# A change to a kernel

A Trainium2 kernel in raw Bass. Each change is traced through the code before it is run; then its result is given, and at the end why.

## The inputs

From the reference program:

~~~python
D_MODEL = 1024
BATCH = 1
SEQ = 256
DEPTH = 1
RET_HEADS = 4
RET_QK_DIM = 128
RET_V_DIM = 256
RET_CHUNK = 128
RET_QK_W = RET_HEADS * RET_QK_DIM
RET_V_W = RET_HEADS * RET_V_DIM
NA_HEADS = 8
NA_HEAD_DIM = 64
NA_W = NA_HEADS * NA_HEAD_DIM
GRID_W = 64
NA_WIN_ROWS = 8
NA_WIN_COLS = 16
NA_Q_BLOCK_COLS = 16
NA_K_BLOCK_COLS = 32
NA_REL_ROWS = 2 * NA_WIN_ROWS - 1
NA_REL_COLS = 2 * NA_WIN_COLS - 1
D_FF = 2816
RMS_EPS = 1e-6
ROPE_BASE = 10000.0
NEG_INF = -1e30
MIX_SPLITS = (RET_QK_W, RET_QK_W, RET_V_W, RET_V_W, NA_W, NA_W, NA_W, D_MODEL, D_MODEL)
MIX_IN_W = sum(MIX_SPLITS)
DEPTH_2 = 2
N_MIXERS = 2
N_MOBA_LAYERS = (DEPTH_2 + 1) // 2
N_DIFF_LAYERS = DEPTH_2 // 2
MOBA_HEAD_DIM = 64
MOBA_HEADS = D_MODEL // MOBA_HEAD_DIM
MOBA_BLOCK = 256
MOBA_TOPK = 3
MOBA_Q_CHUNK = 16
DIFF_HEAD_DIM = 64
DIFF_HEADS = D_MODEL // (2 * DIFF_HEAD_DIM)
DIFF_Q_BLOCK = 128
D_FF_2 = 4 * D_MODEL
ROPE_THETA = 500000.0
MOBA_ROT = MOBA_HEAD_DIM // 4
LN_EPS = 1e-5
def setup_inputs(seed=0):
    out = dict(first_inputs(seed))
    for name, value in second_inputs(seed + 1).items():
        if name != "x":
            out[name + "_2"] = value
    return out
def setup_inputs(seed=0):
    import zlib
    import numpy as np
    out = dict(_drawn_inputs(seed))
    spreads = {}
    factors = {'na_rel_bias': 8.0,
     'ffn2_post_norm': 3.357,
     'diff_lam_q1_2': 5.783,
     'diff_lam_k1_2': 4.168,
     'diff_lam_k2_2': 3.695,
     'diff_subln_g_2': 8.0}
    for name, (base, spread) in spreads.items():
        noise = np.random.default_rng([zlib.crc32(name.encode()), seed]).standard_normal(out[name].shape)
        drawn = base * np.exp(spread * noise) if base else spread * noise
        out[name] = __import__('jax').numpy.asarray(drawn.astype(out[name].dtype))
    for name, factor in factors.items():
        out[name] = (out[name] * factor).astype(out[name].dtype)
    return out
~~~

## The kernel

This version passes the check below. Parts that the changes do not touch are left out, as marked.

~~~python
from contextlib import ExitStack
import math
import numpy as np
import concourse.bass as bass
from concourse import mybir
ALU = mybir.AluOpType
ACT = mybir.ActivationFunctionType
AX = mybir.AxisListType
F32 = mybir.dt.float32
F32R = mybir.dt.float32r
U32 = mybir.dt.uint32
I32 = mybir.dt.int32
P = 128
SEQ = 256
NT = SEQ // P
D = 1024
KD = D // P
BANK = 512
D_FF = 2816
FF_B = 256
N_FF = D_FF // FF_B
# ... lines 22 to 27 stand in the diff
LEAD = 3
RET_H, RET_DK, RET_DV = 4, 128, 256
NA_H, NA_D = 8, 64
# ... lines 31 to 45 left out
QKV_BLOCKS = [("q", 0), ("k", 0), ("v", 0), ("q", 1), ("k", 1), ("v", 1)]
# ... lines 47 to 50 left out
U_MOBA = U_FFN2 + 3 * N_FF
U_MLP1 = U_MOBA + 2 * len(QKV_BLOCKS) + 4
U_DIFF = U_MLP1 + 4 * N_MLP
U_MLP2 = U_DIFF + 2 * len(QKV_BLOCKS) + 4
# ... lines 55 to 61 stand in the diff
LAST_UNIT = {S_FFN1: U_MIX - 1, S_MIX: U_FFN2 - 1, S_FFN2: U_MOBA - 1, S_MOBA: U_MLP1 - 1, S_MLP1: U_DIFF - 1,
             S_DIFF: U_MLP2 - 1, S_MLP2: N_UNITS - 1}
CH_NA, CH_RET, CH_MERGED, CH_MOBA_O, CH_DIFF_O = 0, 4, 12, 20, 28
RMS_STAGES, LN_STAGES = (S_FFN1, S_MIX, S_FFN2), (S_MOBA, S_MLP1, S_DIFF)
BY_UNIT = (S_MIX, S_MOBA, S_DIFF)
ROOTED = (S_MOBA, S_MLP1, S_DIFF, S_MLP2)
PARTS_BEFORE = {S_FFN1: 0, S_MIX: 3, S_FFN2: 5, S_MOBA: 8, S_MLP1: 10, S_DIFF: 13, S_MLP2: 15}
OUT_BANK = {S_FFN1: 0, S_MIX: 4, S_FFN2: 0, S_MOBA: 4, S_MLP1: 0, S_DIFF: 4, S_MLP2: 0}
# ... lines 70 to 77 left out
def by_pairs(b, t, h):
    return h == 0 and (1 <= b and t == 0 or b > S_MOBA)
def pair_no(b, t):
    return b if b <= S_MOBA else 2 * b + t - S_MOBA - 1
# ... lines 82 to 88 left out
             (12, ["S6"], ["O4", "W5"])]
MOBA_SLOTS = ATTENTION + [(13, ["S7", "O5", "W6"], ["O6"]), (14, [], [])]
DIFF_SLOTS = ATTENTION + [(13, ["S7"], ["O5", "W6", "O6"]), (14, [], [])]
# ... lines 92 to 99 stand in the diff
    return 32 * (u // RING + 1)
class Steps:
    def __init__(self, sem):
        self.sem, self.n = sem, 0
# ... lines 104 to 108 left out
def two_blocks_kernel(nc, d, out):
    with ExitStack() as ctx:
        def sb(name, shape, dt=F32):
            return ctx.enter_context(nc.sbuf_tensor(name, shape, dt))
        def sem(name):
            return ctx.enter_context(nc.semaphore(name))
        def at(name, shape, offset):
            return nc.alloc_sbuf_tensor_at(name, shape, F32R, offset=offset)
        w_base = (nc.sbuf_base + 31) // 32 * 32
        w_raw = sb("w_raw", [P, RING, UNIT])
# ... lines 119 to 126 stand in the diff
        piece_acc = sb("piece_acc", [P, 2, BANK])
        piece_sums = sb("piece_sums", [P, 16 * N_PIECE])
        area_base = (nc.sbuf_base + 31) // 32 * 32
        area = sb("area", [P, 13824])
        hT2_hi = at("hT2_hi", [P, 4, SEQ], area_base + 4 * 8192)
        hT2_lo = at("hT2_lo", [P, 4, SEQ], area_base + 4 * 9216)
# ... lines 133 to 141 left out
        c_act = sb("c_act", [P, KD])
        aff_a = sb("aff_a", [P, 4, KD])
        aff_b = sb("aff_b", [P, 4, KD])
# ... lines 145 to 166 left out
        ps = ctx.enter_context(nc.psum_tensor("ps", [P, 8 * BANK], F32))
        def bank(b, n=1):
            return ps[:, b * BANK:(b + n) * BANK]
        def part(off, n, t=None):
            v = area[:, off:off + n]
            return v if t is None else v.rearrange("p (t n) -> p t n", t=t)
        act_s = part(0, NT * MLP_B, NT)
        hid = part(1024, NT * MLP_B, NT)
        zt = part(2048, NT * D, NT)
# ... lines 176 to 192 left out
        q2T = [part(0, 1024, 4), part(1024, 1024, 4)]
        k2T = [part(2048, 1024, 4), part(3072, 1024, 4)]
        v2 = part(4096, 2048, NT)
        stage2 = [part(6144, 1024, NT), part(7168, 1024, NT)]
        o2 = part(8192, 2048, NT)
        probs = [part(10240, 768), part(11008, 768)]
        moba_probsT = part(11776, 768)
        probs_w, diff_probsT = part(11776, 384), part(12160, 384)
        rope2_t = [part(12544 + 128 * i, 128, NT) for i in range(4)]
        causal = part(13056, 3 * P)
        rot2 = part(13440, 4 * 8 * ROT).rearrange("p (c t n) -> p c t n", c=2, t=NT)
        vec_rows, later_rows, adab_rows = area[0:32, 0:P], area[0:64, 4608:4608 + P], area[0:96, 4608 + P:4608 + 2 * P]
        rel = area[0:REL_USED * NA_H, 11264 - P:11264]
        mod_rows = piece_acc[0:96, 0, 0:P]
# ... lines 207 to 212 stand in the diff
        row_ffn = part(12288, D)
        lam_in, lam_prod = part(4096, 4 * HD, 4), part(4096 + 4 * HD, HD)
        ada_mlp = part(4096, 2 * UNIT)
        squares_of = aux[:, 3584:4096].rearrange("p (t n) -> p t n", t=NT)
        quarter_f32 = [aux[:, 3072:3584], aux[:, 3584:4096]]
        sq_dump = part(0, 4 * BANK, 4)
        w_landed = [sem(f"w_landed{i}") for i in range(RING)]
# ... lines 220 to 225 stand in the diff
        x_quarter, z_quarter = sem("x_quarter"), sem("z_quarter")
        xT_done, xT_out, xT_lo_done = sem("xT_done"), sem("xT_out"), sem("xT_lo_done")
# ... lines 228 to 259 left out
        def wait_part(eng, s, t, n):
            if (t, n) == (1, 1):
                eng.wait_ge(w_used, LAST_UNIT[s] + 1)
            elif (t, n) == (1, 0) and s in BY_UNIT:
                eng.wait_ge(w_used, LAST_UNIT[s])
# ... lines 265 to 273 left out
        def _(sp):
            def slot_free(u):
                if u >= RING:
                    sp.wait_ge(w_used, u + 1 - RING)
            def unit(u, src, k):
                slot_free(u)
                dst = w_raw[:, ring_slot(u), :].rearrange("p (k n) -> p k n", k=k)
                sp.dma_start(dst, src).then_inc(w_landed[ring_slot(u)], 32)
            def swiglu_in(u, w, i, half):
                slot_free(u)
                dst = w_raw[:, ring_slot(u), :].rearrange("p (k g f) -> p k g f", k=4, g=2)
                for g in range(2):
                    src = w[:, 4 * half:4 * half + 4, g, i * FF_B:(i + 1) * FF_B]
                    sp.dma_start(dst[:, :, g, :], src).then_inc(w_landed[ring_slot(u)], 16)
            def swiglu(u0, w_in, w_out):
                w_in = w_in.rearrange("(k p) (g f) -> p k g f", p=P, g=2)
                w_out = w_out.rearrange("(b k p) n -> p b k n", p=P, k=2)
                def out_unit(u, i):
# ... lines 292 to 294 left out
                    sp.dma_start(dst, src).then_inc(w_landed[ring_slot(u)], 32)
                def step(u, i):
                    swiglu_in(u, w_in, i + 1, 0)
                    swiglu_in(u + 1, w_in, i + 1, 1)
                    out_unit(u + 2, i)
# ... lines 300 to 302 left out
                for i in range(N_FF - 3):
                    step(u0 + 2 + 3 * i, i)
# ... lines 305 to 309 left out
            def mlp(u0, layer):
                w_up = d["mlp_w_up_2"][layer].rearrange("(k p) f -> p k f", p=P)
# ... lines 312 to 331 stand in the diff
                w_in = w_in.rearrange("(k p) n -> p k n", p=P)
                w_out = w_out.rearrange("(k p) n -> p k n", p=P)
# ... lines 334 to 379 left out
        def _(pe):
# ... lines 381 to 384 left out
            def in_unit(u, lhs, c0, banks, first, last, ch=None, part=False, tiles=range(NT)):
                pe.wait_ge(w_lo, u + 1)
                rhi = hi_w[:, ring_slot(u), :].rearrange("p (k n) -> p k n", k=4)
                rlo = lo_w[:, ring_slot(u), :].rearrange("p (k n) -> p k n", k=4)
                for t in tiles:
                    for k in range(4):
                        c = c0 + k
                        if t == 0 and ch is not None:
                            pe.wait_ge(ch_lo, ch + c + 1)
                        mm = three(bank(banks[t]), lhs[0][:, c, tile(t)], lhs[1][:, c, tile(t)], rhi[:, k, :],
                                   rlo[:, k, :], first and k == 0, last and k == 3)
                    if t == NT - 1:
                        mm.then_inc(w_used, 1)
                    elif part:
                        mm.then_inc(part_done, 1)
            def down_part(u, h, c0, t, n, first, last):
                rhi = hi_w[:, ring_slot(u), :].rearrange("p (k n) -> p k n", k=2)
                rlo = lo_w[:, ring_slot(u), :].rearrange("p (k n) -> p k n", k=2)
                for k in range(2):
                    mm = three(bank(2 * t + n), h[0][:, h[2] + c0 + k, tile(t)], h[1][:, h[2] + c0 + k, tile(t)],
                               rhi[:, k, half_cols(n)], rlo[:, k, half_cols(n)], first and k == 0, last and k == 1)
                return mm
            def down_unit(u, h, c0, first):
                pe.wait_ge(w_lo, u + 1)
                for t in range(NT):
# ... lines 410 to 419 stand in the diff
                if src is x:
                    order = [(unit, n) for unit in rest for n in range(2)]
                else:
# ... lines 423 to 429 stand in the diff
                for u, h, c0, b in units:
                    mm = down_part(u, h, c0, 1, 0, False, u == units[-1][0])
                mm.then_inc(part_done, 1)
                for i, (u, h, c0, b) in enumerate(units):
                    down_part(u, h, c0, 1, 1, False, u == units[-1][0]).then_inc(w_used, 1)
                    if src is x and i < 2:
                        x_quarter_T(s + 1, 0, i, src)
                    if src is zt and i >= 1:
                        x_quarter_T(s + 1, 0, i - 1, src)
            def x_quarter_T(b, t, h, src):
# ... lines 440 to 443 left out
                else:
                    pe.wait_ge(z_quarter, quarter(b - 1 - S_MOBA, t, h))
                for c in range(4):
                    off = quarter_bank(b, t, h) * BANK + c * P
                    mm = pe.transpose(ps[:, off:off + P], src[:, t, (4 * h + c) * P:(4 * h + c + 1) * P], ident[:, :])
                mm.then_inc(xT_done, 1)
            def entry_unit(u, b, t, block, half, between=None):
                if u == 0:
                    pe.wait_ge(first_lo, 1)
                else:
                    pe.wait_ge(w_lo, u + 1)
# ... lines 455 to 460 left out
                for k in range(4):
                    if u == 0 and k == 2:
                        pe.wait_ge(w_lo, 1)
# ... lines 464 to 467 left out
                    mm = three(bank(4 + 2 * block + t), xT_hi[:, 4 * half + k, tile(t)], xT_lo[:, 4 * half + k, tile(t)],
                               rhi[:, k, :], rlo[:, k, :], half == 0 and k == 0, half == 1 and k == 3)
                if t == NT - 1:
                    mm.then_inc(w_used, 1)
# ... lines 472 to 482 left out
            def transposes(src, col0, n, off0):
                for c in range(n):
                    for t in range(NT):
                        off = off0 + c * SEQ + t * P
                        mm = pe.transpose(ps[:, off:off + P], src[:, t, col0 + c * P:col0 + (c + 1) * P], ident[:, :])
# ... lines 488 to 491 left out
            def hidden_T(b, i, chunks):
                pe.wait_ge(hid_done, b + 1)
                transposes(hid, 0, chunks, (4 + 2 * (i % 2)) * BANK).then_inc(hidT, 1)
            def pair_free(b):
                pe.wait_ge(hidT_hi, b - 1)
                pe.wait_ge(hidT_lo, b - 1)
# ... lines 498 to 506 left out
            xT = (xT_hi, xT_lo)
            hT = (hT_hi, hT_lo)
            def swiglu(s, u0, b0, src, sums=None):
                def gate_up(u, b, i, half, busy=True):
                    if half == 0 and busy:
                        pair_free(b)
                    pair = 4 + 2 * (i % 2)
# ... lines 514 to 516 left out
                hidden_T(b0, 0, 2)
                gate_up(u0 + 3, b0 + 1, 1, 1)
                pe.wait_ge(hidT_lo, b0 + 1)
                down_unit(u0 + 4, ffn_hT[0], 0, True)
                for i in range(1, N_FF - 3):
                    u, b = u0 + 2 + 3 * i, b0 + i
                    gate_up(u, b + 1, i + 1, 0)
                    hidden_T(b, i, 2)
                    gate_up(u + 1, b + 1, i + 1, 1)
                    pe.wait_ge(hidT_lo, b + 1)
                    down_unit(u + 2, ffn_hT[i % 3], 0, False)
                for i in (N_FF - 3, N_FF - 2):
                    u, b = u0 + 2 * i + 10, b0 + i
                    gate_up(u, b + 1, i + 1, 0)
                    hidden_T(b, i, 2)
                    gate_up(u + 1, b + 1, i + 1, 1)
                if sums is not None:
# ... lines 534 to 560 stand in the diff
                pair = 4 + 2 * (b % 2)
                in_unit(u0 + 2 * b + half, xT, 4 * half, [pair, pair + 1], half == 0, half == 1, tiles=tiles)
            pe.wait_ge(ld_ident, 16)
# ... lines 564 to 574 left out
            def ret_scores(h):
# ... lines 576 to 578 left out
                for m in range(NT):
                    off = (h % 2) * BANK + m * SEQ
                    mm = pe.matmul(ps[:, off:off + SEQ], kT[:, h, m * P:(m + 1) * P], qT[:, h, :],
                                   start=True, stop=True)
                mm.then_inc(ret_s, 1)
            def ret_outputs(h):
# ... lines 585 to 589 left out
                for t in range(NT):
                    for m in range(NT):
                        off = (2 + h % 2) * BANK + t * RET_DV
                        mm = pe.matmul(ps[:, off:off + RET_DV],
                                       ret_probs[h % 2][:, m * SEQ + t * P:m * SEQ + (t + 1) * P],
                                       v_nat[:, m, h * RET_DV:(h + 1) * RET_DV], start=m == 0, stop=m == NT - 1)
                mm.then_inc(ret_y, 1)
            def na_scores_of(pair):
                pe.wait_ge(headT_out, 4)
                pe.wait_ge(ret_p, RET_H)
                if pair >= 1:
                    pe.wait_ge(at_m, 2 * pair)
                for e in range(2):
                    row = slice(NA_D * e, NA_D * e + NA_D)
                    for t in range(NT):
                        off = e * BANK + t * SEQ
                        mm = pe.matmul(ps[:, off:off + SEQ], nqT[row, pair, t * P:(t + 1) * P], nkT[row, pair, :],
                                       start=True, stop=True)
                mm.then_inc(at_s, 2)
            def na_weights_T(h):
# ... lines 610 to 613 left out
                for m in range(NT):
                    for t in range(NT):
                        off = 2 * BANK + m * SEQ + t * P
                        src = na_probs[h % 2][:, t * SEQ + m * P:t * SEQ + (m + 1) * P]
                        mm = pe.transpose(ps[:, off:off + P], src, ident[:, :])
                mm.then_inc(at_t, 1)
            def na_outputs(h):
# ... lines 621 to 624 left out
                for t in range(NT):
                    for m in range(NT):
                        off = 3 * BANK + t * NA_D
                        mm = pe.matmul(ps[:, off:off + NA_D],
                                       na_probsT[h % 2][:, m * SEQ + t * P:m * SEQ + (t + 1) * P],
                                       nv[:, m, h * NA_D:(h + 1) * NA_D], start=m == 0, stop=m == NT - 1)
                mm.then_inc(at_o, 1)
# ... lines 632 to 664 left out
            for n in range(2):
# ... lines 666 to 669 left out
                pair = 6 - 2 * n
                in_unit(u + n, hT, 0, [pair, pair + 1], True, True)
            pe.wait_ge(ch_lo, CH_RET + KD)
# ... lines 673 to 691 left out
            def attention(s, u0, pb, hb, ab, ch_o, diff):
# ... lines 693 to 699 left out
                def scores(c):
# ... lines 701 to 703 left out
                    for e in range(2):
# ... lines 705 to 707 left out
                        mm = pe.matmul(ps[:, e * BANK + P:e * BANK + 3 * P], q2T[half][row, j, P:SEQ],
                                       k2T[half][row, j, :], start=True, stop=True)
                    mm.then_inc(at_s, 1)
                def weights_T(c):
# ... lines 712 to 719 left out
                    for j in range(n):
                        off = 2 * BANK + j * P
                        mm = pe.transpose(ps[:, off:off + P], src[:, j * P:(j + 1) * P], ident[:, :])
                    mm.then_inc(at_t, 1)
                def outputs(c):
# ... lines 725 to 729 left out
                    for e in range(n_e):
# ... lines 731 to 736 left out
                        mm = pe.matmul(ps[:, off + width:off + 2 * width], pT[:, 2 * P:3 * P], v2[:, 1, col],
                                       start=False, stop=True)
                    mm.then_inc(at_o, 1)
                def outputs_T(pair):
                    pe.wait_ge(at_out, ab + 2 * pair + 2)
                    if diff:
                        pe.wait_ge(at_norm, NORMED[pair])
# ... lines 744 to 755 left out
                def busy(b, n):
# ... lines 757 to 759 left out
                def last_quarter(n, t, c):
# ... lines 761 to 763 left out
                    for k in range(c, c + 2):
                        if t == 0:
                            pe.wait_ge(ch_lo, ch_o + 4 + k + 1)
                        mm = three(bank(4 + n + 2 * t), xT_hi[:, 4 + k, tile(t)], xT_lo[:, 4 + k, tile(t)],
# ... lines 768 to 771 left out
                for slot, between, events in DIFF_SLOTS if diff else MOBA_SLOTS:
# ... lines 773 to 786 left out
                    elif slot == 14:
# ... lines 788 to 796 left out
                        pe.wait_ge(w_lo, u0 + 15)
                        last_quarter(0, 0, 0)
                        outputs_T(3)
                        pe.wait_ge(w_lo, u0 + 16)
# ... lines 801 to 803 left out
                        for n in range(2):
                            last_quarter(n, 1, 0)
                            last_quarter(n, 1, 2).then_inc(w_used, 1)
                        for h in range(2):
                            x_quarter_T(s + 1, 0, h, zt)
# ... lines 809 to 813 left out
                        else:
                            quadrant_sums(PIECES_A, N_PIECE - PIECES_A, 3)
# ... lines 816 to 824 stand in the diff
                if u >= N_UNITS:
                    return
                act.wait_ge(w_landed[ring_slot(u)], landed(u))
                act.activation(hi_w[:, ring_slot(u), :], w_raw[:, ring_slot(u), :], ACT.Copy).then_inc(w_hi, 1)
            def chunk_his(first, n, off, dst, dst0, scale=None):
                for k in range(n):
                    act.wait_ge(chunksT, first + (k | 1) + 1)
                    src = ps[:, off(k):off(k) + SEQ]
                    act.activation(dst[:, dst0 + k, :], src, ACT.Copy,
                                   scale=1.0 if scale is None else scale[:, k:k + 1]).then_inc(ch_act, 1)
# ... lines 835 to 853 left out
            def normalise(s, t):
                act.wait_ge(shift_done, 2 * (s - S_MOBA) + t + 1)
# ... lines 856 to 862 left out
            def x_squares(s, t):
                if s >= 0:
                    act.wait_ge(x_quarter, quarter(s, t, 1))
                act.activation(zt[:, t, :], x[:, t, :], ACT.Square, accum_out=sq_x[:, t:t + 1]).then_inc(xsq_done, 1)
# ... lines 867 to 898 left out
            def swiglu(u0, b0, n, between=None):
                def activation(b, i):
                    act.wait_ge(w_used, u0 + 2 if i == 0 else u0 + 3 * i + 1 + (i == N_FF - 1) * -1)
                    if i >= 1:
                        act.wait_ge(hid_done, b)
                    for t in range(NT):
                        pair = 4 + 2 * (i % 2)
                        ins = act.activation(act_s[:, t, 0:FF_B], ps[:, (pair + t) * BANK:(pair + t) * BANK + FF_B],
                                             ACT.Silu, scale=rstd_x[:, t:t + 1])
                    ins.then_inc(act_done, 1)
                def hidden_hi(b, i):
                    act.wait_ge(hidT, b + 1)
                    off = (4 + 2 * (i % 2)) * BANK
                    hi, _, c0 = ffn_hT[i % 3]
                    act.activation(hi[:, c0:c0 + 2, :], ps[:, off:off + 2 * SEQ].rearrange("p (c n) -> p c n", c=2),
                                   ACT.Copy).then_inc(hidT_hi, 1)
                split_hi(u0 + LEAD + 1)
                act.wait_ge(rstd_x_done, n)
                activation(b0, 0)
                for i in range(N_FF - 2):
                    u, b = u0 + 2 + 3 * i, b0 + i
                    split_hi(u + LEAD)
                    hidden_hi(b, i)
                    split_hi(u + LEAD + 1)
                    activation(b + 1, i + 1)
                    split_hi(u + LEAD + 2)
                    if i == 3 and between is not None:
                        between()
                next_unit = u0 + 3 * N_FF
                split_hi(next_unit - 1)
                hidden_hi(b0 + N_FF - 2, N_FF - 2)
                activation(b0 + N_FF - 1, N_FF - 1)
# ... lines 931 to 937 stand in the diff
                        act.wait_ge(hid_done, b)
                    pair = 4 + 2 * (i % 2)
                    act.activation(act_s, bank(pair, 2).rearrange("p (t n) -> p t n", t=NT), ACT.Relu)\
                       .then_inc(act_done, 1)
                def hidden_hi(b, i):
                    act.wait_ge(hidT, b + 1)
                    pair = 4 + 2 * (i % 2)
# ... lines 945 to 964 stand in the diff
                vector(vec_rows[col:col + KD, :], d[name].rearrange("o (k p) -> (o k) p", p=P))
            act.wait_ge(table_zero, 2)
            act.activation(table_in[:, 1:2], table_in[:, 0:1], ACT.Copy)
            act.wait_ge(vec_out, 1)
            f1 = vec_cols[:, C_F1:C_F1 + KD]
            quarter_out(0, 0, 0, f1)
            act.wait_ge(first_landed, 32)
            act.activation(hi_w[:, 0, 0:UNIT // 2], w_raw[:, 0, 0:UNIT // 2], ACT.Copy).then_inc(first_hi, 1)
            act.wait_ge(w_landed[0], 32)
            act.activation(hi_w[:, 0, UNIT // 2:UNIT], w_raw[:, 0, UNIT // 2:UNIT], ACT.Copy).then_inc(w_hi, 1)
            quarter_out(0, 1, 0, f1)
            quarter_out(0, 0, 1, f1)
            split_hi(1)
            quarter_out(0, 1, 1, f1)
            for u in range(2, AHEAD):
                split_hi(u)
            for t in range(NT):
                x_squares(-1, t)
            act.activation(c_act[:, :], vec_cols[:, C_C:C_C + KD], ACT.Silu).then_inc(c_done, 1)
            swiglu(U_FFN1, B_FFN1, 1, small_vectors)
            after_rms(S_FFN1, U_MIX, vec_cols[:, C_MIX:C_MIX + KD])
            def mix_out(b):
                name, j = MIX_BLOCKS[b]
                act.wait_ge(w_used, U_MIX + 2 * b + 2)
# ... lines 989 to 1007 left out
            for slot in range(2 * N_MIX):
                if slot % 2 == 0 and slot >= 2:
                    mix_out(slot // 2 - 1)
                if 0 <= slot - 16 < NA_H:
# ... lines 1012 to 1015 left out
                    act.activation(na_probsT[h % 2], bank(2), ACT.Copy).then_inc(at_p, 1)
# ... lines 1017 to 1057 left out
            def attention(u0, pb, hb, ab, ch_o, diff):
                def project_out(b):
                    name, j = QKV_BLOCKS[b]
                    n = 2 * j + (name == "k")
                    act.wait_ge(w_used, u0 + 2 * b + 2)
# ... lines 1063 to 1068 left out
                def weights_out(c):
# ... lines 1070 to 1073 left out
                    act.activation(dst[:, 0:n], ps[:, 2 * BANK:2 * BANK + n], ACT.Copy).then_inc(at_p, 1)
# ... lines 1075 to 1095 left out
                def modulation_rows(n):
                    act.wait_ge(mod_T, n + 1)
                    rows, off = (32, 3 * BANK + SEQ) if n else (64, 3 * BANK)
                    act.activation(mod_rows[0:rows, :], ps[0:rows, off:off + P], ACT.Copy).then_inc(mod_row, 1)
# ... lines 1100 to 1144 left out
                if diff:
# ... lines 1146 to 1153 left out
                    split_hi(u0 + 18)
                else:
                    split_hi(u0 + 18)
                    pair_his(2)
                    weights_out(7)
                    pair_his(3)
# ... lines 1160 to 1170 stand in the diff
            act.activation(z, z, ACT.Identity, scale=rstd[:, 0:1], bias=shift[:, 0:1]).then_inc(side_normed, 1)
            root_of(S_MLP2, 1)
        @block.vector
        def _(vec):
# ... lines 1175 to 1178 left out
            def split_lo(u):
                if u >= N_UNITS:
                    return
                vec.wait_ge(w_hi, u + 1)
                vec.tensor_tensor(lo_w[:, ring_slot(u), :], w_raw[:, ring_slot(u), :], hi_w[:, ring_slot(u), :].bitcast(F32),
                                  ALU.subtract).then_inc(w_lo, 1)
            def chunk_los(first, n, off, hi, lo, dst0, scale=None):
# ... lines 1186 to 1195 left out
            def quarter_split(b, t, h):
                src = quarter_f32[quarter_buffer(b, t, h)].rearrange("p (c n) -> p c n", c=4)
                hi, lo = xT_hi[:, 4 * h:4 * h + 4, tile(t)], xT_lo[:, 4 * h:4 * h + 4, tile(t)]
                if by_pairs(b, t, h):
# ... lines 1200 to 1203 left out
                    hi, lo, src = hi[:, 2:4, :], lo[:, 2:4, :], src[:, 2:4, :]
                vec.wait_ge(xT_out, entry_quarter(b, t, h))
                then(vec.tensor_copy(hi, src))
                vec.tensor_tensor(lo, src, hi.bitcast(F32), ALU.subtract).then_inc(xT_lo_done, 1)
# ... lines 1208 to 1267 left out
            def ln_gated(s, t, h):
                wait_part(vec, s, t, h)
                if (t, h) == (0, 0):
                    vec.wait_ge(ld_row, 16 * 3 * (s - S_MOBA + 2))
# ... lines 1272 to 1322 left out
            def x_update(s, t):
                vec.wait_ge(z_quarter, quarter(s - S_MOBA, t, 1))
                then(vec.tensor_tensor(x[:, t, :], zt[:, t, :], row_g, ALU.mult))
                vec.tensor_tensor(x[:, t, :], x[:, t, :], row_b, ALU.add).then_inc(x_new, 1)
# ... lines 1327 to 1346 left out
            def hidden_lo(b, i, chunks, h):
                hi, lo, c0 = h
                vec.wait_ge(hidT_hi, b + 1)
                src = ps[:, (4 + 2 * (i % 2)) * BANK:(4 + 2 * (i % 2)) * BANK + chunks * SEQ]
                vec.tensor_tensor(lo[:, c0:c0 + chunks, :], src.rearrange("p (c n) -> p c n", c=chunks),
                                  hi[:, c0:c0 + chunks, :].bitcast(F32), ALU.subtract).then_inc(hidT_lo, 1)
            def piece_half(p, half, buf):
                vec.wait_ge(mod_landed[half], 16 * p + 16)
                acc = piece_acc[:, 0, :]
                for k in range(4):
# ... lines 1357 to 1362 left out
                    else:
                        vec.wait_ge(mod_step, KD * p + c)
# ... lines 1365 to 1367 left out
            def piece_fold(p):
                vec.wait_ge(mod_step, KD * p + KD)
# ... lines 1370 to 1379 left out
            def swiglu(u0, b0, first, p0, n_pieces, between=None, sums=None):
                def product(b, i):
                    vec.wait_ge(act_done, b + 1)
                    if i >= 1:
                        vec.wait_ge(hidT, b)
                    for t in range(NT):
                        off = (4 + 2 * (i % 2) + t) * BANK + FF_B
                        ins = vec.scalar_tensor_tensor(out=hid[:, t, 0:FF_B], in0=ps[:, off:off + FF_B],
                                                       scalar=rstd_x[:, t:t + 1], in1=act_s[:, t, 0:FF_B],
                                                       op0=ALU.mult, op1=ALU.mult)
                    ins.then_inc(hid_done, 1)
                split_lo(u0 + LEAD + 1)
                product(b0, 0)
                for i in range(N_FF - 2):
# ... lines 1394 to 1401 left out
                    split_lo(u + LEAD + 1)
                    product(b + 1, i + 1)
                    if piece is not None:
                        piece_fold(piece)
                    split_lo(u + LEAD + 2)
                    if i == 3 and between is not None:
                        between()
                next_unit = u0 + 3 * N_FF
                split_lo(next_unit - 1)
                hidden_lo(b0 + N_FF - 2, N_FF - 2, 2, ffn_hT[(N_FF - 2) % 3])
                product(b0 + N_FF - 1, N_FF - 1)
                if sums is not None:
                    sums()
                hidden_lo(b0 + N_FF - 1, N_FF - 1, 2, ffn_hT[(N_FF - 1) % 3])
                split_lo(next_unit)
                split_lo(next_unit + 1)
            def modulation_half(p0, q):
# ... lines 1419 to 1451 stand in the diff
                for g in (1, 4):
                    then(vec.tensor_scalar(mods[:, 0, g:g + 2, :], mods[:, 0, g:g + 2, :], 1.0, None, ALU.add))
                then(vec.tensor_scalar(mods[:, 1, 1, :], mods[:, 1, 1, :], 1.0, None, ALU.add))
# ... lines 1455 to 1463 left out
            def mod_affine(j):
                layer, g = (0, 3) if j == 1 else (1, 3 * (j - 2))
                mods = mod_cols[:, :].rearrange("p (l g k) -> p l g k", l=2, g=6)
                ln_g = vec_cols[:, C_LNG:C_LNG + 4 * KD].rearrange("p (j k) -> p j k", k=KD)
                ln_b = vec_cols[:, C_LNB:C_LNB + 4 * KD].rearrange("p (j k) -> p j k", k=KD)
# ... lines 1469 to 1506 left out
            vec.tensor_tensor(lo_w[:, 0, 0:UNIT // 2], w_raw[:, 0, 0:UNIT // 2], hi_w[:, 0, 0:UNIT // 2].bitcast(F32),
                              ALU.subtract).then_inc(first_lo, 1)
            vec.wait_ge(w_hi, 1)
            vec.tensor_tensor(lo_w[:, 0, UNIT // 2:UNIT], w_raw[:, 0, UNIT // 2:UNIT],
                              hi_w[:, 0, UNIT // 2:UNIT].bitcast(F32), ALU.subtract).then_inc(w_lo, 1)
# ... lines 1512 to 1603 left out
            def both(first):
                return bank(first, 2).rearrange("p (t n) -> p t n", t=NT)
            u = U_MIX + 2 * N_MIX
            cols = [slice(0, BANK), slice(BANK, 2 * BANK)]
            chunk_los(CH_RET, KD, lambda k: k * SEQ, xT_hi, xT_lo, 0)
            split_lo(u + AHEAD)
            for n in range(2):
                vec.wait_ge(w_used, u + n + 1)
# ... lines 1612 to 1616 left out
            def merge(n):
                vec.wait_ge(w_used, u + 4 + 2 * n)
# ... lines 1619 to 1633 left out
            def attention(u0, pb, hb, ab, ch_o, diff):
# ... lines 1635 to 1650 left out
                def heads_out(n):
                    vec.wait_ge(headT, hb + n + 1)
                    dst = [q2T[0], k2T[0], q2T[1], k2T[1]][n]
                    vec.tensor_copy(dst, bank(0, 2).rearrange("p (c n) -> p c n", c=4)).then_inc(headT_out, 1)
# ... lines 1655 to 1785 left out
                if diff:
# ... lines 1787 to 1798 left out
                    split_lo(u0 + 18)
                else:
                    outputs(6)
                    pair_los(2)
                    split_lo(u0 + 18)
                    outputs(7)
# ... lines 1805 to 1815 stand in the diff
            def vector(dst, src):
                pool.dma_start(dst, src).then_inc(ld_vec2, 16)
# ... lines 1818 to 1823 left out
            def modulation(p0, n, buf):
                for p in range(p0, p0 + n):
                    layer, i = p // (N_PIECE // 2), p % (N_PIECE // 2)
                    for half in range(2):
                        if p >= 1:
                            pool.wait_ge(mod_step, KD * (p - 1) + 4 * half + 4)
# ... lines 1830 to 1832 left out
            pool.wait_ge(w_lo, AHEAD)
# ... lines 1834 to 1843 left out
            pool.wait_ge(w_lo, RING + 1)
# ... lines 1845 to 1869 left out
            pool.wait_ge(mod_step, KD * PIECES[0])
# ... lines 1871 to 1903 left out
            pool.wait_ge(ld_row, 16 * 3 * (S_MLP2 - S_MOBA + 2))
# ... lines 1905 to 1941 left out
    return run(nc, [arrays], core_ids=[0]).results[0]["out_0"]
~~~

## The check

Each version is built for the chip and then run in the instruction-level simulator with its race detector on. The run must end, and the outputs must be finite and agree with the reference within bounds. A version can fail by a data race, a semaphore race, a deadlock, NaN or inf, wrong values, a read of memory that it has not written, or a refusal by the build. The simulator fills memory that was never written with NaN and refuses most reads of bytes that still belong to an earlier tile.

## Change 1, to the kernel above

~~~diff
--- before.py
+++ after.py
@@ -22,6 +22,9 @@
 D_MLP = 4096
 MLP_B = 512
 N_MLP = D_MLP // MLP_B
+N_NAT = 2
+TURN_B = 256
+N_TURN = (D_MLP - N_NAT * MLP_B) // TURN_B
 UNIT = 2048
 RING = 6
 AHEAD = 4
@@ -55,7 +58,8 @@
 N_UNITS = U_MLP2 + 4 * N_MLP
 B_FFN1, B_FFN2 = 0, N_FF
 B_MLP1 = 2 * N_FF
-B_MLP2 = B_MLP1 + N_MLP
+B_MLP2 = B_MLP1 + N_NAT
+T_MLP1, T_MLP2 = 0, N_TURN
 PB_MIX, PB_MOBA = 0, N_MIX
 PB_DIFF = N_MIX + len(QKV_BLOCKS)
 S_FFN1, S_MIX, S_FFN2, S_MOBA, S_MLP1, S_DIFF, S_MLP2 = range(7)
@@ -92,8 +96,12 @@
 PAIR_BANK, NORMED = (4, 5, 0, 1), (1, 2, 3, 4)
 N_PIECE = 24
 PIECES = (8, 9, 7)
-MLP_HALVES = (0, 2, 4, 7, 9, 11, 14, 14)
+MLP_HALVES = (0, 1, 2) + tuple(3 + n // 2 + (n > 16) for n in range(22))
 PIECES_A = 16
+def turned_up(j):
+    return 4 * N_NAT - 2 + 2 * j - (j == N_TURN - 1)
+def turned_down(j):
+    return 4 * N_MLP - N_TURN + j if j >= N_TURN - 4 else 4 * N_NAT + 3 + 2 * j
 def ring_slot(u):
     return u % RING
 def landed(u):
@@ -119,8 +127,8 @@
         lo_w = at("lo_w", [P, RING, UNIT], w_base)
         hi_w = sb("hi_w", [P, RING, UNIT], F32R)
         x = sb("x", [P, NT, D])
-        xT_hi = sb("xT_hi", [P, KD, SEQ], F32R)
-        xT_lo = sb("xT_lo", [P, KD, SEQ], F32R)
+        xT_both = sb("xT", [P, KD, 2, SEQ], F32R)
+        xT_hi, xT_lo = xT_both[:, :, 0, :], xT_both[:, :, 1, :]
         hT_hi = sb("hT_hi", [P, 4, SEQ], F32R)
         hT_lo = sb("hT_lo", [P, 4, SEQ], F32R)
         aux = sb("aux", [P, 4096])
@@ -207,6 +215,8 @@
         row_a, row_g, row_b = (aux[:, i * D:(i + 1) * D] for i in range(3))
         ffn_hT = [(hT_hi, hT_lo, 0), (hT_hi, hT_lo, 2), (hT2_hi, hT2_lo, 0)]
         mlp_hT = [(hT_hi, hT_lo, 0), (hT2_hi, hT2_lo, 0)]
+        turned_hT = [(hT_hi, hT_lo, 0), (hT_hi, hT_lo, 2), (hT2_hi, hT2_lo, 0), (hT2_hi, hT2_lo, 2)]
+        turned_lo, turned_sum, turned_sq = part(0, 512, 2), part(512, 512, 2), part(1024, 512, 2)
         relu_t = [aux[:, 1024 + 512 * i:1536 + 512 * i] for i in range(2)]
         rot1 = aux[:, 2048:2304].rearrange("p (c t n) -> p c t n", c=2, t=NT)
         rope1_t = [aux[:, 2304 + 256 * i:2560 + 256 * i] for i in range(4)]
@@ -220,6 +230,8 @@
         w_hi, w_lo, w_used = sem("w_hi"), sem("w_lo"), sem("w_used")
         act_done, hid_done = sem("act_done"), sem("hid_done")
         hidT, hidT_hi, hidT_lo = sem("hidT"), sem("hidT_hi"), sem("hidT_lo")
+        up_low, up_sum, up_sq = sem("up_low"), sem("up_sum"), sem("up_squared")
+        turned_hi_done, turned_lo_done = sem("turned_hi"), sem("turned_lo")
         part_done = sem("part_done")
         sq_done = sem("sq_done")
         shift_done = sem("shift_done")
@@ -312,20 +324,26 @@
                 w_dn = d["mlp_w_down_2"][layer].rearrange("(b k p) n -> p b k n", p=P, k=2)
                 def up(u, i, half):
                     unit(u, w_up[:, 4 * half:4 * half + 4, i * MLP_B:(i + 1) * MLP_B], 4)
-                def down(u, i, half):
-                    src = w_dn[:, 2 * i + half:2 * i + half + 1, :, :].rearrange("p b k n -> p (b k) n")
-                    unit(u, src, 2)
-                def step(u, i):
-                    up(u, i + 1, 0)
-                    up(u + 1, i + 1, 1)
-                    down(u + 2, i, 0)
-                    down(u + 3, i, 1)
-                up(u0, 0, 0)
-                up(u0 + 1, 0, 1)
-                for i in range(N_MLP - 1):
-                    step(u0 + 2 + 4 * i, i)
+                def up_turned(j):
+                    c = N_NAT * MLP_B + j * TURN_B
+                    unit(u0 + turned_up(j), w_up[:, :, c:c + TURN_B], KD)
+                def down(u, b):
+                    unit(u, w_dn[:, b:b + 1, :, :].rearrange("p b k n -> p (b k) n"), 2)
+                for i in range(N_NAT):
+                    for half in range(2):
+                        up(u0 + 2 * i + half, i, half)
                 for half in range(2):
-                    down(u0 + 4 * N_MLP - 2 + half, N_MLP - 1, half)
+                    down(u0 + 4 + half, half)
+                for j in range(2):
+                    up_turned(j)
+                    down(u0 + 7 + 2 * j, 2 + j)
+                for j in range(2, N_TURN - 2):
+                    up_turned(j)
+                    down(u0 + turned_down(j - 2), 4 + j - 2)
+                up_turned(N_TURN - 2)
+                up_turned(N_TURN - 1)
+                for j in range(N_TURN - 4, N_TURN):
+                    down(u0 + turned_down(j), 4 + j)
             def square(u, w, n, half):
                 unit(u, w[:, 4 * half:4 * half + 4, n * BANK:(n + 1) * BANK], 4)
             def qkv_out(u0, w_in, w_out):
@@ -410,10 +428,10 @@
                     for n in range(2):
                         mm = down_part(u, h, c0, t, n, first, False)
                 mm.then_inc(w_used, 1)
-            def down_tail(s, units, last_T, src):
+            def down_tail(s, units, last_T, src, lo_done=hidT_lo):
                 (u, h, c0, b), rest = units[0], units[1:]
                 pe.wait_ge(w_lo, u + 1)
-                pe.wait_ge(hidT_lo, b + 1)
+                pe.wait_ge(lo_done, b + 1)
                 for n in range(2):
                     down_part(u, h, c0, 0, n, False, False)
                 last_T()
@@ -423,7 +441,7 @@
                     order = [(unit, n) for n in range(2) for unit in rest]
                 for (u, h, c0, b), n in order:
                     pe.wait_ge(w_lo, u + 1)
-                    pe.wait_ge(hidT_lo, b + 1)
+                    pe.wait_ge(lo_done, b + 1)
                     mm = down_part(u, h, c0, 0, n, False, u == units[-1][0])
                     if u == units[-1][0]:
                         mm.then_inc(part_done, 1)
@@ -534,27 +552,48 @@
                     quadrant_sums(*sums, 7)
                 down_tail(s, [(u0 + 2 * N_FF + i, ffn_hT[i % 3], 0, b0 + i) for i in range(N_FF - 3, N_FF)],
                           lambda: hidden_T(b0 + N_FF - 1, N_FF - 1, 2), x)
-            def mlp(s, u0, b0):
-                def up(u, b, i, half, busy=True):
-                    if half == 0 and busy:
-                        pair_free(b)
-                    pair = 4 + 2 * (i % 2)
-                    in_unit(u, xT, 4 * half, [pair, pair + 1], half == 0, half == 1)
+            def mlp(s, u0, b0, t0):
+                def up_turned(j):
+                    u, pair = u0 + turned_up(j), 4 + 2 * (j % 2)
+                    if j < 2:
+                        pe.wait_ge(hidT_lo, b0 + j + 1)
+                    else:
+                        pe.wait_ge(up_sum, t0 + j - 1)
+                    pe.wait_ge(w_lo, u + 1)
+                    whi = hi_w[:, ring_slot(u), :].rearrange("p (k f) -> p k f", k=KD)
+                    wlo = lo_w[:, ring_slot(u), :].rearrange("p (k f) -> p k f", k=KD)
+                    for f in range(2):
+                        dst, cols = bank(pair + f), slice(f * P, (f + 1) * P)
+                        for k in range(KD):
+                            both = xT_both[:, k, :, :].rearrange("p s n -> p (s n)")
+                            if k > 0:
+                                pe.matmul(dst[:, 0:SEQ], wlo[:, k, cols], xT_hi[:, k, :], start=False, stop=False)
+                            mm = pe.matmul(dst, whi[:, k, cols], both, start=k == 0, stop=k == KD - 1)
+                            if k == 0:
+                                pe.matmul(dst[:, 0:SEQ], wlo[:, k, cols], xT_hi[:, k, :], start=False, stop=False)
+                    mm.then_inc(w_used, 1)
+                def down_turned(j):
+                    pe.wait_ge(turned_lo_done, t0 + j + 1)
+                    down_unit(u0 + turned_down(j), turned_hT[j % 4], 0, False)
                 entry(u0, s, zt)
-                for i in range(N_MLP - 1):
-                    u, b = u0 + 2 + 4 * i, b0 + i
-                    if i >= 1:
-                        up(u, b + 1, i + 1, 0)
-                    hidden_T(b, i, 4)
-                    up(u + 1, b + 1, i + 1, 1)
-                    pe.wait_ge(hidT_lo, b + 1)
-                    down_unit(u + 2, mlp_hT[i % 2], 0, i == 0)
-                    if i < N_MLP - 2:
-                        down_unit(u + 3, mlp_hT[i % 2], 2, False)
-                hidden_T(b0 + N_MLP - 1, N_MLP - 1, 4)
-                tail = [(N_MLP - 2, 1), (N_MLP - 1, 0), (N_MLP - 1, 1)]
-                down_tail(s, [(u0 + 4 * i + 4 + half - (i == N_MLP - 1) * 2, mlp_hT[i % 2], 2 * half, b0 + i) for i, half in tail],
-                          lambda: None, None if s == S_MLP2 else zt)
+                hidden_T(b0, 0, 4)
+                in_unit(u0 + 3, xT, 4, [6, 7], False, True)
+                for half in range(2):
+                    pe.wait_ge(hidT_lo, b0 + 1)
+                    down_unit(u0 + 4 + half, mlp_hT[0], 2 * half, half == 0)
+                hidden_T(b0 + 1, 1, 4)
+                for j in range(2):
+                    up_turned(j)
+                    pe.wait_ge(hidT_lo, b0 + 2)
+                    down_unit(u0 + 7 + 2 * j, mlp_hT[1], 2 * j, False)
+                for j in range(2, N_TURN - 2):
+                    up_turned(j)
+                    down_turned(j - 2)
+                up_turned(N_TURN - 2)
+                up_turned(N_TURN - 1)
+                down_turned(N_TURN - 4)
+                down_tail(s, [(u0 + turned_down(j), turned_hT[j % 4], 0, t0 + j) for j in range(N_TURN - 3, N_TURN)],
+                          lambda: None, None if s == S_MLP2 else zt, turned_lo_done)
             def proj(u0, pb, b, half, tiles=range(NT)):
                 if b >= 2 and half == 0 and 0 in tiles:
                     pe.wait_ge(proj_out, pb + b - 1)
@@ -816,9 +855,9 @@
                     if slot == 5 and diff:
                         modulation_rows_2()
             attention(S_MOBA, U_MOBA, PB_MOBA, 4, NA_H, CH_MOBA_O, False)
-            mlp(S_MLP1, U_MLP1, B_MLP1)
+            mlp(S_MLP1, U_MLP1, B_MLP1, T_MLP1)
             attention(S_DIFF, U_DIFF, PB_DIFF, 8, NA_H + 8, CH_DIFF_O, True)
-            mlp(S_MLP2, U_MLP2, B_MLP2)
+            mlp(S_MLP2, U_MLP2, B_MLP2, T_MLP2)
         @block.scalar
         def _(act):
             def split_hi(u):
@@ -931,7 +970,7 @@
                 hidden_hi(b0 + N_FF - 1, N_FF - 1)
                 split_hi(next_unit)
                 split_hi(next_unit + 1)
-            def mlp(u0, b0):
+            def mlp(u0, b0, t0):
                 def activation(b, i):
                     act.wait_ge(w_used, u0 + 2 if i == 0 else u0 + 4 * i)
                     if i >= 1:
@@ -945,20 +984,38 @@
                     hi, _, c0 = mlp_hT[i % 2]
                     act.activation(hi[:, c0:c0 + 4, :], bank(pair, 2).rearrange("p (c n) -> p c n", c=4),
                                    ACT.Copy).then_inc(hidT_hi, 1)
-                split_hi(u0 + LEAD + 1)
+                def low_part(j):
+                    act.wait_ge(w_used, u0 + turned_up(j) + 1)
+                    if j >= 1:
+                        act.wait_ge(up_sum, t0 + j)
+                    pair = bank(4 + 2 * (j % 2), 2).rearrange("p (f s n) -> p f s n", f=2, s=2)
+                    act.activation(turned_lo, pair[:, :, 1, :], ACT.Copy).then_inc(up_low, 1)
+                def turned_hi(j):
+                    act.wait_ge(up_sq, t0 + j + 1)
+                    hi, _, c0 = turned_hT[j % 4]
+                    act.activation(hi[:, c0:c0 + 2, :], turned_sq, ACT.Copy).then_inc(turned_hi_done, 1)
+                split_hi(u0 + 4)
                 activation(b0, 0)
-                for i in range(N_MLP - 1):
-                    u, b = u0 + 2 + 4 * i, b0 + i
-                    split_hi(u + LEAD)
-                    hidden_hi(b, i)
-                    split_hi(u + LEAD + 1)
-                    activation(b + 1, i + 1)
-                    split_hi(u + LEAD + 2)
-                    split_hi(u + LEAD + 3)
-                hidden_hi(b0 + N_MLP - 1, N_MLP - 1)
+                split_hi(u0 + 5)
+                hidden_hi(b0, 0)
+                split_hi(u0 + 6)
+                activation(b0 + 1, 1)
+                for u in range(7, 10):
+                    split_hi(u0 + u)
+                hidden_hi(b0 + 1, 1)
+                for j in range(N_TURN - 1):
+                    low_part(j)
+                    split_hi(u0 + 10 + 2 * j)
+                    turned_hi(j)
+                    if j < N_TURN - 2:
+                        split_hi(u0 + 11 + 2 * j)
+                low_part(N_TURN - 1)
+                split_hi(u0 + 31)
+                turned_hi(N_TURN - 1)
+                split_hi(u0 + 32)
                 if u0 == U_MLP1:
-                    split_hi(u0 + 4 * N_MLP + 1)
-                    split_hi(u0 + 4 * N_MLP + 2)
+                    split_hi(u0 + 33)
+                    split_hi(u0 + 34)
             def vector(dst, src):
                 act.dma_start(dst, src).then_inc(ld_vec, 16)
             for col, name in ((C_F1, "ffn1_pre_norm"), (C_MIX, "mix_pre_norm"), (C_F2, "ffn2_pre_norm"), (C_C, "c_2")):
@@ -1160,11 +1217,11 @@
                     act.activation(table_in[:, 2:3], table_in[:, 0:1], ACT.Sqrt)
             attention(U_MOBA, PB_MOBA, 4, NA_H, CH_MOBA_O, False)
             after_ln(S_MOBA, U_MLP1)
-            mlp(U_MLP1, B_MLP1)
+            mlp(U_MLP1, B_MLP1, T_MLP1)
             after_ln(S_MLP1, U_DIFF)
             attention(U_DIFF, PB_DIFF, 8, NA_H + 8, CH_DIFF_O, True)
             after_ln(S_DIFF, U_MLP2)
-            mlp(U_MLP2, B_MLP2)
+            mlp(U_MLP2, B_MLP2, T_MLP2)
             root_of(S_MLP2, 0)
             act.wait_ge(shift_done, NT * (S_MLP2 - S_MOBA) + 1)
             z = zt[:, 0, half_cols(1)]
@@ -1419,33 +1476,56 @@
                 piece_half(p0 + q // 2, q % 2, ada_mlp)
                 if q % 2 == 1:
                     piece_fold(p0 + q // 2)
-            def mlp(u0, b0, s_before, p0=None):
+            def mlp(u0, b0, t0, s_before, p0=None):
                 def product(b, i):
                     vec.wait_ge(act_done, b + 1)
                     if i >= 1:
                         vec.wait_ge(hidT, b)
                     vec.tensor_tensor(hid, act_s, act_s, ALU.mult).then_inc(hid_done, 1)
-                split_lo(u0 + LEAD + 1)
+                def turned_square(j):
+                    pair = bank(4 + 2 * (j % 2), 2).rearrange("p (f s n) -> p f s n", f=2, s=2)
+                    vec.wait_ge(up_low, t0 + j + 1)
+                    vec.tensor_tensor(turned_sum, pair[:, :, 0, :], turned_lo, ALU.add).then_inc(up_sum, 1)
+                    vec.wait_ge(up_sum, t0 + j + 1)
+                    vec.scalar_tensor_tensor(out=turned_sq, in0=turned_sum, scalar=0.0, in1=turned_sum, op0=ALU.max,
+                                             op1=ALU.mult).then_inc(up_sq, 1)
+                def turned_low(j):
+                    hi, lo, c0 = turned_hT[j % 4]
+                    vec.wait_ge(turned_hi_done, t0 + j + 1)
+                    vec.tensor_tensor(lo[:, c0:c0 + 2, :], turned_sq, hi[:, c0:c0 + 2, :].bitcast(F32), ALU.subtract)\
+                       .then_inc(turned_lo_done, 1)
+                def modulations(i):
+                    if p0 is not None:
+                        for q in range(MLP_HALVES[i], MLP_HALVES[i + 1]):
+                            modulation_half(p0, q)
+                split_lo(u0 + 4)
                 product(b0, 0)
-                for i in range(N_MLP - 1):
-                    u, b = u0 + 2 + 4 * i, b0 + i
-                    halves = [] if p0 is None else list(range(MLP_HALVES[i], MLP_HALVES[i + 1]))
-                    split_lo(u + LEAD)
-                    hidden_lo(b, i, 4, mlp_hT[i % 2])
-                    for q in halves[:1]:
-                        modulation_half(p0, q)
-                    split_lo(u + LEAD + 1)
-                    product(b + 1, i + 1)
-                    split_lo(u + LEAD + 2)
-                    for q in halves[1:]:
-                        modulation_half(p0, q)
-                    if i == 1:
-                        for t in range(NT):
-                            x_update(s_before, t)
-                    split_lo(u + LEAD + 3)
-                hidden_lo(b0 + N_MLP - 1, N_MLP - 1, 4, mlp_hT[(N_MLP - 1) % 2])
+                split_lo(u0 + 5)
+                hidden_lo(b0, 0, 4, mlp_hT[0])
+                modulations(0)
+                split_lo(u0 + 6)
+                product(b0 + 1, 1)
+                split_lo(u0 + 7)
+                modulations(1)
+                for u in range(8, 10):
+                    split_lo(u0 + u)
+                hidden_lo(b0 + 1, 1, 4, mlp_hT[1])
+                for j in range(N_TURN - 1):
+                    turned_square(j)
+                    split_lo(u0 + 10 + 2 * j)
+                    if j < 2:
+                        x_update(s_before, j)
+                    modulations(2 * j + 2)
+                    turned_low(j)
+                    if j < N_TURN - 2:
+                        split_lo(u0 + 11 + 2 * j)
+                        modulations(2 * j + 3)
+                turned_square(N_TURN - 1)
+                split_lo(u0 + 31)
+                turned_low(N_TURN - 1)
+                split_lo(u0 + 32)
                 if u0 == U_MLP1:
-                    split_lo(u0 + 4 * N_MLP + 1)
+                    split_lo(u0 + 33)
             def first_modulation():
                 mod_columns(1, 7, 0, 64)
                 mods = mod_cols[:, :].rearrange("p (l g k) -> p l g k", l=2, g=6)
@@ -1805,11 +1885,11 @@
                     pair_los(3)
             attention(U_MOBA, PB_MOBA, 4, NA_H, CH_MOBA_O, False)
             after_ln(S_MOBA, U_MLP1)
-            mlp(U_MLP1, B_MLP1, S_MOBA, PIECES[0] + PIECES[1])
+            mlp(U_MLP1, B_MLP1, T_MLP1, S_MOBA, PIECES[0] + PIECES[1])
             after_ln(S_MLP1, U_DIFF)
             attention(U_DIFF, PB_DIFF, 8, NA_H + 8, CH_DIFF_O, True)
             after_ln(S_DIFF, U_MLP2)
-            mlp(U_MLP2, B_MLP2, S_DIFF)
+            mlp(U_MLP2, B_MLP2, T_MLP2, S_DIFF)
             finish()
         @block.gpsimd
         def _(pool):
~~~

### Trace

1. Hunks in order.
   - Constants: `N_NAT = 2`, `TURN_B = 256`, so `N_TURN = (4096-1024)//256 = 12`.
   - `B_MLP2` becomes `B_MLP1 + 2`; `T_MLP1, T_MLP2 = 0, 12`; `MLP_HALVES` gets new values; `turned_up` and `turned_down` are new.
   - `xT_hi`/`xT_lo` become views of one `xT_both`.
   - `turned_hT` lies over hT and hT2; `turned_lo`, `turned_sum`, `turned_sq` lie in area 0:1536.
   - Five semaphores are added.
   - The SP unit order, `down_tail`'s `lo_done`, and `mlp` on PE, ACT and vector are rewritten.
   - The calls pass T_*.

2. Unit numbering. `turned_up(j)` is 6+2j with 11 corrected to 27: 6, 8, 10, ..., 26, 27. `turned_down(j)` is 11+2j for j<8 (11..25), then 20+j (28..31). SP issues 0-3, 4, 5, 6, 7, 8, 9, then 10, 11, ..., 24, 25, 26, 27, 28-31: 32 units in ascending order. PE: entry consumes 0-2 (the old loop skipped `up` at i=0), `in_unit(u0 + 3)`, 4, 5, 6, 7, 8, 9, pairs up to 24, 25, then 26, 27, `down_turned(8)`=28, tail 29-31. Landing slots and `w_used` counts therefore stay aligned.

3. Shapes. Up source `w_up[:, :, c:c+256]` is [128,8,256] = 2048, matching `k=KD`. Down block `4 + j` covers rows 1024+256j, the same features as column c. Natural blocks 0,1 use `mlp_hT[0]` and 2,3 use `mlp_hT[1]` at c0 2j. No weight is missed or doubled.

4. The turned matmul. Stationary `whi[:, k, cols]` is 128 columns; moving `both` is 512 contiguous values, [hi | lo], and output is one bank. At k=0 the `start` matmul covers the whole bank before `wlo` accumulates into 0:SEQ, so no second clear drops anything. For k>0 `wlo` comes first, and the last instruction at k=7, f=1 is the full `mm` carrying the increment. The Trainium skill on TensorE says matmuls complete in program order, so that increment also covers f=0. Result: columns 0:256 hold hi·hi + lo·hi, columns 256:512 hold whi·xlo.

5. Is the elementwise step right and legal? `low_part` copies s=1 of both banks to SBUF. The vector add has one PSUM input and one SBUF input, respecting the one-PSUM-input limit in the skill's PSUM page. Then max(sum,0)*sum equals relu squared. `vec.wait_ge(up_sum, t0 + j + 1)` closes the same-engine read-after-write. Outputs are [P,2,256], matching `hi[:, c0:c0 + 2, :]`.

6. PSUM reuse.
   - up_turned(0), banks 4,5: `hidT_lo >= b0+1` follows the last reader, block 0's low part.
   - up_turned(1), banks 6,7: `hidT_lo >= b0+2`.
   - j=2: `up_sum >= t0+1` means the sum of j=0 is done, and ACT's read came earlier through `up_low`.
   - j=7: t0+6, the sum of 5. j=11: t0+10, the sum of 9.
   - ACT and vector reads of one pair are ordered by `up_low`.

   These waits leave no collision.

7. Does `turned_lo`/`turned_sum` overwrite a live act_s, or `turned_sq` a live hid? low_part(0) waits `w_used >= u0+7`. Before unit 6, PE ran `hidden_T(b0 + 1, 1, 4)`, which waited for the last product. Thus act_s is dead, and the hid transposes have completed too. Reuse over j: `turned_lo` is guarded by `act.wait_ge(up_sum, t0 + j)`; `turned_sq` is rewritten only after turned_low(j), which waited `turned_hi_done`. Both are ordered.

8. Hidden slots. turned_hi(j) writes slot j%4, last read by down_turned(j-4). It depends on `w_used` of up j. For j=4, up 14 follows down_turned(1), so slot 0's reader is past. For j=10 and 11, down_turned(7) precedes up 26. For j=0,1, units 4 and 5 precede unit 6. For j=2,3, hT2 is read by units 7 and 9, both before unit 10. Every writer follows its reader.

9. Could the ring deadlock? Split u needs unit u-6 used. ACT splits 7, 8, 9 after activation(b0+1), which waited for units 0-3: satisfied. In turn j, low_part waits for unit 6+2j, then splits 10+2j (needs 4+2j) and 11+2j (needs 5+2j): always available. low_part(3) needs units 11 and 12; those need low splits 11 and 12 plus turned_lo_done 1, which vector gives in turns 0 and 1. j=10 splits 30 only; then low_part(11) needs unit 27, split in turn 8. Splits 31, 32, 33 need 25, 26, 27; 34 needs 28, which needs turned_lo_done 9. On vector, turned_square precedes split_lo, while ACT does split_hi before turned_hi, so neither waits in a circle.

10. Modulation. `MLP_HALVES` is 0,1,2,3,3,4,4,...,10,10,11,12,13,13,14,14, 25 entries. Calls run 0..22 in order; call 22 takes range(13,14). That makes 14 halves for seven pieces. x_update moves from after four halves to after two and three, so it asks for fewer modulation steps first. Pool's lines are mostly left out, but with fewer prior halves there is no new wait on them.

11. Counts. Each MLP adds two to hidT, hid_done, act_done, hidT_hi and hidT_lo, matching B_MLP2, and twelve to the turned semaphores, matching T_MLP2. Each new semaphore has one incrementing engine, so no different increment can meet a wait.

12. Tail. Units 29-31 carry b = t0+9..11 and wait `lo_done` at b+1. `down_part` adds h[2], so c0=0 is right. The z transposes come after turned_lo_done t0+12 and hence after all reads of banks 4-7. Reuse of area 0:2048 by later vector head copies: vector is past its own reads, and the printed tail puts `part_done` behind that same wait. Their remaining lines are left out.

13. The split view. `xT_both` has the former combined size. Printed uses index chunk and tile, `.bitcast` keeps the element size, and `chunk_his` writes one chunk. Some pair copies are left out; a flattening over chunks there cannot be seen. Up reads of xT follow entry, which uses all quarters of both tiles, while the next stage's quarters are transposed only after all ups.

14. Weighing: no fault was reached. The riskiest new access is turned_hi over a hidden slot still read by PE, closed by `act.wait_ge(w_used, u0 + turned_up(j) + 1)` through `up_sq`. Residual risk lies in unseen uses of xT and the B_* counts. The forecast is that the check will be met.

Verdict before the run: it passes the check (chance of passing: 88 in 100).

### Result

The version passed the check. It also gave the right result on a Trainium2 chip.

## Why change 1 passed

A near version failed with a data race:

~~~text
RaceCondition: Single-core race (core 0)
WRITE(w_raw) without proper synchronization with prior op WRITE(w_raw) that updates w_landed1 to 800, but this WRITE only waited on w_landed1 >= 768. Both are SDMA packets (numbered per (queue, engine) ring, over the whole run, in the order their producers registered them): prior is packets on HWDGE queue of SP (qSPDynamicHW) engines 0,1,2,3,4,5,6,7,8,9,10,11,12,13,14,15 (#194 on engine 0); current is packets on HWDGE queue of SP (qSPDynamicHW) engines 0,1,2,3,4,5,6,7,8,9,10,11,12,13,14,15 (#195 on engine 0): same ring (engine 0), but no packet from #194 up to (not including) #195 carries DMB  [cut]
[cut]
~~~

From that version to this one:

~~~diff
--- before.py
+++ after.py
@@ -97,10 +97,10 @@
 N_PIECE = 24
 PIECES = (8, 9, 7)
-MLP_HALVES = (0, 1, 2, 2, 3, 3, 4) + tuple(5 + h for h in range(9)) + (14,) * 9
+MLP_HALVES = (0, 1, 2) + tuple(3 + n // 2 + (n > 16) for n in range(22))
 PIECES_A = 16
 def turned_up(j):
     return 4 * N_NAT - 2 + 2 * j - (j == N_TURN - 1)
 def turned_down(j):
-    return 4 * N_NAT + 3 + 2 * j - max(0, j - N_TURN + 4)
+    return 4 * N_MLP - N_TURN + j if j >= N_TURN - 4 else 4 * N_NAT + 3 + 2 * j
 def ring_slot(u):
     return u % RING
~~~

The easiest break is unit numbering: every unit needs its own number, since `ring_slot(u)`, `slot_free(u)` and `landed(u)` all derive from it. `turned_up(11)` is 6 + 22 - 1 = 27, after 26 for j = 10. `turned_down` gives 11 to 25 for j = 0 to 7; then `4 * N_MLP - N_TURN + j if j >= N_TURN - 4` gives 28 to 31. With 0 to 5, 7 and 9 these make 32 distinct units, issued in ascending order.

The near version's `4 * N_NAT + 3 + 2 * j - max(0, j - N_TURN + 4)` gives 27, 28, 29, 30 for j = 8 to 11. Unit 27 is then issued twice and 31 never. Both issues pass the same `w_used` wait in `slot_free` and write the same `w_raw` slot, with nothing between them. The message shows that: the prior write raises `w_landed1` to 800 = 32 · 25, while the current one had only 768 = 32 · 24 behind it. The message does not name the units, so the duplicate 27 is the likely pair; the `MLP_HALVES` change does not touch `w_raw`. The code decides the case; the DMA page agrees that two DMAs on one queue are unordered without the completion semaphore.

The trace in hindsight. Step 2 decided it: its sequences 6 to 26 then 27, 11 to 25 and 28 to 31, with 0 to 5, 7 and 9, recount to 32 units without a repeat, exactly what the near version lacked. Steps 6 to 9 close PSUM reuse, hidden slots and the ring with correct waits, and step 10's 25 entries and 14 halves recount. Step 2's account of `entry` and steps 10, 12 and 13 rest partly on left-out lines (pool, later stages, pair copies); the pass settles those doubts for the simulator, and the right chip result supports them.

To carry over. When a change renumbers units in a ring whose slot, free-wait and landing count come from the number, list every index the new formulas give, edge trips included, and check that none repeats or is missing.
